# A change to a kernel

A Trainium2 kernel in raw Bass. Each change is traced through the code before it is run; then its result is given, and at the end why.

## The inputs

From the reference program:

~~~python
D_MODEL = 2048
BATCH = 1
SEQ = 256
DEPTH = 2
N_MIXERS = 2
HEAD_DIM = 128
MIX_WIDTH = D_MODEL
N_MEM_HEADS = 4
N_MIX_HEADS = (MIX_WIDTH - N_MEM_HEADS * HEAD_DIM) // HEAD_DIM
N_KV_GROUPS = 2
HEADS_PER_GROUP = N_MIX_HEADS // N_KV_GROUPS
N_MEM = 256
Q_BLOCK = 128
CMP_LEN = 32
CMP_STRIDE = 16
CMP_HIDDEN = 2 * HEAD_DIM
SEL_BLOCK = 64
N_SEL = 16
WINDOW = 512
N_BRANCH = 3
D_FF = 5632
CONV_WIDTH = 3
ROPE_THETA = 10000.0
NORM_EPS = 1e-6
SB_COLS = 3 * N_MIX_HEADS * HEAD_DIM + N_MEM_HEADS * HEAD_DIM
NSA_COLS = (N_MIX_HEADS * HEAD_DIM + 6 * N_KV_GROUPS * HEAD_DIM
            + N_BRANCH * N_MIX_HEADS + N_MEM_HEADS * HEAD_DIM)
kernel_name = "hybrid_stickbreak_nsa_memory_convffn"
_drawn_inputs = setup_inputs
def setup_inputs(seed: int = 0) -> dict:
    key = jax.random.key(seed)
    ks = jax.random.split(key, 16)
    f32 = jnp.float32
    n_sb = len(range(0, DEPTH, N_MIXERS))
    n_nsa = len(range(1, DEPTH, N_MIXERS))
    def normal(k, shape, scale):
        return jax.random.normal(k, shape, f32) * scale
    positions = (jax.random.randint(ks[2], (BATCH, 1), 0, 4096, dtype=jnp.int32)
                 + jnp.arange(SEQ, dtype=jnp.int32)[None, :])
    return {
        "x": normal(ks[0], (BATCH, SEQ, D_MODEL), 1.0),
        "mem": normal(ks[1], (BATCH, N_MEM, D_MODEL), 1.0),
        "positions": positions,
        "norm_g": 1.0 + normal(ks[3], (DEPTH, 5, D_MODEL), 0.05),
        "w_in_sb": normal(ks[4], (n_sb, D_MODEL, SB_COLS), D_MODEL ** -0.5),
        "w_in_nsa": normal(ks[5], (n_nsa, D_MODEL, NSA_COLS), D_MODEL ** -0.5),
        "cmp_pe": normal(ks[6], (n_nsa, 2, CMP_LEN, HEAD_DIM), 0.1),
        "cmp_w1": normal(ks[7], (n_nsa, 2, CMP_LEN * HEAD_DIM, CMP_HIDDEN), (CMP_LEN * HEAD_DIM) ** -0.5),
        "cmp_w2": normal(ks[8], (n_nsa, 2, CMP_HIDDEN, HEAD_DIM), CMP_HIDDEN ** -0.5),
        "w_mem_kv": normal(ks[9], (DEPTH, D_MODEL, 2 * N_MEM_HEADS * HEAD_DIM), D_MODEL ** -0.5),
        "w_o": normal(ks[10], (DEPTH, MIX_WIDTH, D_MODEL), MIX_WIDTH ** -0.5),
        "w_ffn_gate": normal(ks[11], (DEPTH, D_MODEL, D_FF), D_MODEL ** -0.5),
        "w_ffn_up": normal(ks[12], (DEPTH, D_MODEL, D_FF), D_MODEL ** -0.5),
        "ffn_conv_w": normal(ks[13], (DEPTH, CONV_WIDTH, D_FF), CONV_WIDTH ** -0.5),
        "ffn_conv_b": normal(ks[14], (DEPTH, D_FF), 0.01),
        "w_ffn_down": normal(ks[15], (DEPTH, D_FF, D_MODEL), D_FF ** -0.5),
    }
def setup_inputs(seed=0):
    import zlib
    import numpy as np
    out = dict(_drawn_inputs(seed))
    spreads = {}
    factors = {'ffn_conv_b': 7.036}
    for name, (base, spread) in spreads.items():
        noise = np.random.default_rng([zlib.crc32(name.encode()), seed]).standard_normal(out[name].shape)
        drawn = base * np.exp(spread * noise) if base else spread * noise
        out[name] = __import__('jax').numpy.asarray(drawn.astype(out[name].dtype))
    for name, factor in factors.items():
        out[name] = (out[name] * factor).astype(out[name].dtype)
    return out
~~~

## The kernel

This version passes the check below. Parts that the changes do not touch are left out, as marked.

~~~python
import itertools
from contextlib import ExitStack
import numpy as np
import concourse.bass as bass
from concourse import mybir
F32 = mybir.dt.float32
F32R = mybir.dt.float32r
BF16 = mybir.dt.bfloat16
I32 = mybir.dt.int32
ACT = mybir.ActivationFunctionType
ALU = mybir.AluOpType
AX_X = mybir.AxisListType.X
P = 128
T = 256
D = 2048
DT = D // P
DFF = 5632
FT = DFF // P
W = 512
# ... lines 20 to 27 left out
RING = 4
LEAD = 3
PAIRS = DFF // W
# ... lines 31 to 40 left out
class Chunk:
    def __init__(self, name, w, ci, x, banks, kts=range(0, DT, 2), kind="wide", gate=None):
        self.name, self.w, self.ci, self.x, self.banks = name, w, ci, x, banks
        self.kts, self.kind, self.gate = list(kts), kind, gate
# ... lines 45 to 48 left out
class Plan:
# ... lines 50 to 60 left out
    def run(self, c):
        for p in range(len(c.kts)):
            self.put(c, p)
    def at(self, name, p=-1, off=0):
# ... lines 65 to 68 left out
def schedule():
# ... lines 70 to 77 left out
    for i, n in enumerate(names):
        s.run(s.chunk(n, "in0", i, "h", (0, 1) if i % 2 == 0 else (2, 3), gate=("h", 0) if i == 0 else None))
    def projection(l):
        order = [12, 14, 0, 2, 4, 6, 8, 10]
        cs = [s.chunk(f"o{l}{c}", f"out{l}", c, "o", (0, 1) if c % 2 == 0 else (2, 3),
                      kts=order if c < 2 else range(0, DT, 2), gate=("o", l) if c < 2 else None) for c in range(4)]
# ... lines 84 to 88 left out
    def ffn(l):
# ... lines 90 to 92 left out
        for c in range(4):
            s.run(s.chunk(f"d{l}{c}", f"down{l}", c, "mid", (0, 1) if c % 2 == 0 else (2, 3), kts=range(0, FT, 2),
# ... lines 95 to 100 left out
    s.put(s.chunk("gates", "gates", 0, "h", (4,), kts=[0], kind="gates"), 0)
    cmp = [s.chunk(f"cmp{k}", "cmp", k, "blk", (5 - k,), kts=range(0, CMP_LEN, 4), kind="cmp") for k in range(2)]
    cmps = [(c, p) for c in cmp for p in range(8)]
    n = 0
    for i, name in enumerate(("kskw", "vsvw", "qm1", "qa")):
# ... lines 106 to 115 left out
    cs = [s.chunk(f"o1{c}", "out1", c, "o", (2, 3) if c % 2 == 0 else (0, 1),
                  kts=order if c < 2 else range(0, DT, 2), gate=("o", 1) if c < 2 else None) for c in range(4)]
# ... lines 118 to 123 left out
    at, do = s.at, s.do
    def stage(name, turn, dest, banks=(6, 7), rope=0, scale="h", apart=1):
        k = len(s.staged)
        s.staged.append((name, banks, dest, rope, scale))
# ... lines 128 to 141 left out
    def post(k, names, feeds):
        last = at(names[3])
        for c, n in enumerate(names if k == 1 else names[:3]):
# ... lines 145 to 176 left out
    for q, t in enumerate((1, 2, 5, 9)):
# ... lines 178 to 201 left out
    for h, t in enumerate(heads):
# ... lines 203 to 276 left out
PLAN = schedule()
def build(nc, A):
    with ExitStack() as ctx:
        def sb(name, shape, dt=F32, stack=ctx):
            return stack.enter_context(nc.sbuf_tensor(name, shape, dt))
        def sem(name):
            return ctx.enter_context(nc.semaphore(name))
        views = itertools.count()
        def region(tensors):
            v = next(views)
            with ExitStack() as over:
                return [sb(f"{n}_{v}", s, dt, over) for n, s, dt in tensors]
        sb("front", [P, 96])
        x = sb("x", [P, 2, D])
        xT, = region([("xT", [P, DT, 2, T], F32)])
        _, y = region([("h_front", [P, DT, T], F32), ("y", [P, 4, 2, W], F32)])
        row_h, mem_a, mem_b = region([("row_h", [P, D], F32), ("mem_a", [P, 4, T], F32), ("mem_b", [P, 4, T], F32)])
        h = sb("h", [P, DT, 2, T], F32R)
        raw = [sb(f"raw{k}", [P, 2 * W]) for k in range(RING)]
        hi = [sb(f"hi{k}", [P, 2 * W], F32R) for k in range(RING)]
        lo = [sb(f"lo{k}", [P, 2 * W], F32R) for k in range(RING)]
        mem_c, = region([("mem_c", [P, 4, T], F32)])
        st = sb("st", [P, 2, 2, W])
        vcmp, hs, ehid, eg, hidp = region([
            ("vcmp", [P, GROUPS, P], F32), ("hs", [P, 2, 2, 2 * NC], F32), ("ehid", [P, 3, 4 * NC], F32),
            ("eg", [P, 2, 3 * HEADS], F32), ("hidp", [P, T], F32)])
        mem_d, = region([("mem_d", [P, 4, T], F32)])
        cv = sb("cv", [P, 2, W])
        mf = sb("mf", [P, 2, W])
# ... lines 306 to 318 stand in the diff
        _, _, kT, kc, vc = region([
            ("o_a", [P, DT, 2, T], F32R), ("q4_a", [P, 2, 4, T], F32), ("kT", [P, GROUPS, 2, T + 16], F32),
            ("kc", [P, GROUPS, T], F32), ("vc", [P, GROUPS, T], F32)])
        blk0, blk1, blkf0, blkf1, gt = region([
            ("blk0", [P, CMP_LEN, 4 * NC], F32R), ("blk1", [P, CMP_LEN, 4 * NC], F32R),
            ("blkf0", [P, CMP_LEN, 2 * NC], F32), ("blkf1", [P, CMP_LEN, 2 * NC], F32), ("gt", [P, T], F32)])
        common = [("gap", [P, 64], F32), ("km", [P, MEM_HEADS, T], F32), ("vm", [P, 2, W], F32), ("qm", [P, MEM_HEADS, T], F32),
                  ("pm", [P, 2, T], F32), ("ptm", [P, 2, T], F32)]
        (amem, memT, _, km, vm, qm, pm, ptm, v4, ab, rl, sph, spl, aw, row0) = region(
            [("amem", [P, DT, 2, T], F32R), ("memT", [P, DT, T], F32), *common, ("v4", [P, 2, 2, W], F32),
             ("ab", [P, 384], F32), ("rl", [P, 384], F32), ("sph", [P, 384], F32R), ("spl", [P, 384], F32R), ("aw", [P, 384], F32),
             ("row0", [P, D], F32)])
        shadow = [("o_b", [P, DT, 2, T], F32R), ("memT_b", [P, DT, T], F32)] + [(n + "_b", s, d) for n, s, d in common]
        (v1, cosf, sinf, ropeD, w2, pe, ps0, ps1, psc, pts, ptw, G) = region(
            shadow + [("v1", [P, 2, W], F32), ("cosf", [P, 2, P], F32), ("sinf", [P, 2, P], F32),
                      ("ropeD", [P, 2, 2, W], F32), ("w2", [P, 2, 2, P], F32),
                      ("pe", [P, 2, CMP_LEN], F32), ("ps0", [P, 2, P], F32), ("ps1", [P, 2, T], F32),
                      ("psc", [P, 2, 16], F32), ("pts", [P, W], F32), ("ptw", [P, W], F32),
                      ("G", [P, HEADS, 6], F32)])[len(shadow):]
        row2, = region(shadow + [("v1_c", [P, 2, W], F32), ("row2", [P, D], F32)])[len(shadow) + 1:]
        ang, red, tmp = region(shadow + [("v1_d", [P, 2, W], F32), ("cos_d", [P, 2, P], F32), ("sin_d", [P, 2, P], F32),
                                         ("ang", [P, P], F32), ("red", [P, P], F32), ("tmp", [P, P], F32)])[-3:]
        msq, = region(shadow + [("msq", [P, 2, 4 * T], F32)])[len(shadow):]
        sb("region", [P, FT, 2, T], F32R)
        blk, blkf = [blk0, blk1], [blkf0, blkf1]
        quarters = [[memT[:, 4 * q:4 * q + 4, :] for q in range(4)], [m[:] for m in (mem_a, mem_b, mem_c, mem_d)]]
        rows = [row0, row_h, row2, row_h]
        operand = {"h": h, "amem": amem, "o": o, "mid": mid}
        B = [ctx.enter_context(nc.psum_tensor(f"bank{b}", [P, W], F32)) for b in range(8)]
        landed = [sem(f"landed{k}") for k in range(RING)]
        hi_done, lo_done, piece_done = sem("hi_done"), sem("lo_done"), sem("piece_done")
        staged, roped = sem("staged"), sem("roped")
        turned, copied, kept = sem("turned"), sem("copied"), sem("kept")
        xturned, xhi_done, h_done = sem("xturned"), sem("xhi_done"), sem("h_done")
        mhi_done, mlo_done = sem("mhi_done"), sem("mlo_done")
# ... lines 354 to 360 stand in the diff
        conv_step, conv_done, silu_done, mf_done = sem("conv_step"), sem("conv_done"), sem("silu_done"), sem("mf_done")
        s_taps, s_shift, mturned = sem("s_taps"), sem("s_shift"), sem("mturned")
        rxp_ready, rxp_done = sem("rxp_ready"), sem("rxp_done")
        midhi_done, mid_done = sem("midhi_done"), sem("mid_done")
        ms_ready, mb_ready, me_ready, mp_ready, mt_ready, mpt_ready, mv_ready, mo_done = (sem(n) for n in (
            "ms_ready", "mb_ready", "me_ready", "mp_ready", "mt_ready", "mpt_ready", "mv_ready", "mo_done"))
        z_ready, abs_ready, ln_ready, sp_ready, c_ready, a_ready = (sem(n) for n in (
            "z_ready", "abs_ready", "ln_ready", "sp_ready", "c_ready", "a_ready"))
        neg_done = sem("neg_done")
        pv_ready, ho_done = sem("pv_ready"), sem("ho_done")
        ns_ready, nb0_ready, nb1_ready, ne0_ready, ne1_ready, np_ready, nt_ready, npt_act, npt_dve = (sem(n) for n in (
            "ns_ready", "nb0_ready", "nb1_ready", "ne0_ready", "ne1_ready", "np_ready", "nt_ready", "npt_act", "npt_dve"))
        gt_done, gtT_done, gexp_done, g_done = sem("gt_done"), sem("gtT_done"), sem("gexp_done"), sem("g_done")
        win_done, blkhi_done, blk_done = sem("win_done"), sem("blkhi_done"), sem("blk_done")
        hid_evac, hidT_done, hexp_done, hs_done = sem("hid_evac"), sem("hidT_done"), sem("hexp_done"), sem("hs_done")
        cmpm_done, cmp_done = sem("cmpm_done"), sem("cmp_done")
        ang_done, sin_done, cos_done, trig_done = sem("ang_done"), sem("sin_done"), sem("cos_done"), sem("trig_done")
        s_gains, s_small, s_x = sem("s_gains"), sem("s_small"), [sem(f"s_x{t}") for t in range(2)]
        s_xt = [sem(f"s_xt{q}") for q in range(4)]
        s_mem = [sem(f"s_mem{q}") for q in range(4)]
        s_first, s_first_mem, s_second_mem, warm_set = (sem(n) for n in ("s_first", "s_first_mem", "s_second_mem", "warm_set"))
        first_whi, first_wlo, first_mhi, first_mlo = (sem(n) for n in ("first_whi", "first_wlo", "first_mhi", "first_mlo"))
        s_row, s_l1, s_out = sem("s_row"), sem("s_l1"), sem("s_out")
        act_step, dve_step, pool_step = sem("act_step"), sem("dve_step"), sem("pool_step")
        ident = cst[:, C_IDENT:C_IDENT + P]
        identb, stick_mask = msk[:, M_IDENT:M_IDENT + P], msk[:, M_STICK:M_STICK + P]
        causal_mask = msk[:, M_CAUSAL:M_CAUSAL + P]
        def col(c):
            return cst[:, c:c + 1]
        SMALL = 16 * 2
        L1_LOADS = 16 * 3
        TICKS = len(PLAN.pieces)
        APART = {t: name for name in ("o03", "o13", "d13") for t in PLAN.chunks[name].ticks[-RING:]}
        NORMS = [0, 2, 3, 5, 7]
        FEED_GAIN = [(0, 0), (0, 2), (1, 0), (1, 2)]
        ROPED = [k for k, v in enumerate(PLAN.staged) if v[3]]
        PARTS = {k: sum(v[3] for v in PLAN.staged[:k + 1]) for k in ROPED}
        COPIED = [k for k, v in enumerate(PLAN.staged) if v[2] != "ffn"]
        ON_PE = [k for k in COPIED if PLAN.staged[k][0] not in BY_BLOCKS]
        FFN = [k for k, v in enumerate(PLAN.staged) if v[2] == "ffn"]
        def kv_piece(c, p):
            return A[c.w][c.ci] if c.kind == "gates" else A[c.w][c.ci, c.kts[p] // (4 if c.kind == "cmp" else 2)]
        def size(c):
            return DT * 3 * HEADS if c.kind == "gates" else 2 * W
        def steps(engine, tick):
            return PLAN.steps[engine].get(tick, ())
        def half(t):
            return slice(t * P, (t + 1) * P)
        def scale_of(scale):
            return {"m": rmem, "h": rx, "p": rxp}[scale]
# ... lines 411 to 422 left out
        def _(sp_):
            def load(n):
                c, p = PLAN.pieces[n]
                k = n % RING
                if n == 0:
                    sp_.dma_start(raw[0][:, 0:W], kv_piece(c, p)[:, 0:W]).then_inc(s_first, 16)
                    sp_.dma_start(memT[:, 0:1, :], A["memT"][:, 0:1, :]).then_inc(s_first_mem, 16)
                    sp_.dma_start(raw[0][:, W:2 * W], kv_piece(c, p)[:, W:2 * W]).then_inc(landed[0], 16)
                    sp_.dma_start(memT[:, 1:2, :], A["memT"][:, 1:2, :]).then_inc(s_second_mem, 16)
                    return
                if n >= RING:
                    sp_.wait_ge(lo_done, n - RING + 1)
                sp_.dma_start(raw[k][:, 0:size(c)], kv_piece(c, p)).then_inc(landed[k], 16)
            def load_mem(l, q):
                if l:
                    sp_.wait_ge(mf_done, 2 * PAIRS)
                    sp_.wait_ge(piece_done, PLAN.at(f"u0.{PAIRS - 1}") + 1)
                if (l, q) == (0, 0):
                    sp_.dma_start(memT[:, 2:4, :], A["memT"][:, 2:4, :]).then_inc(s_mem[q], 16)
                else:
                    sp_.dma_start(quarters[l][q], A["memT"][:, 4 * q:4 * q + 4, :]).then_inc(s_mem[q], 16)
            def load_xt(q):
                sp_.dma_start(xT[:, 4 * q:4 * q + 4, 1, :], A["xT"][:, 4 * q:4 * q + 4, :]).then_inc(s_xt[q], 16)
            def load_x(t):
                sp_.dma_start(x[:, t, :], A["x"][:, t, :]).then_inc(s_x[t], 16)
            def gain_row(k):
                if k in (1, 3):
                    sp_.wait_ge(piece_done, PLAN.at(f"u{k // 2}.{PAIRS - 1}") + 1)
                elif k == 2:
                    sp_.wait_ge(roped, PARTS[ROPED[-1]])
                sp_.dma_start(rows[k][:], A["post_gains"][k]).then_inc(s_row, 16)
            def small1():
                sp_.wait_ge(piece_done, PLAN.at("d03") + 1)
                sp_.dma_start(pos[:], A["positions"]).then_inc(s_l1, 16)
                sp_.dma_start(w2[:], A["cmp_w2"]).then_inc(s_l1, 16)
                sp_.dma_start(pe[:], A["cmp_pe"]).then_inc(s_l1, 16)
            def taps_row(n, part):
                l, i = divmod(n, PAIRS)
                if i:
                    sp_.wait_ge(conv_done, n)
                else:
                    sp_.wait_ge(y_gain, 8 * (2 * l + 1))
                rs_ = slice(2 - 2 * part, 4 - 2 * part)
                sp_.dma_start(taps[:, rs_, :], A["taps"][l, i][:, rs_, :]).then_inc(s_taps, 16)
            def shift(n):
                k = FFN[2 * n]
                sp_.wait_ge(staged, 2 * k + 2)
                for p0, p1 in ((0, P - 16), (P - 16, P - 1)):
                    sp_.dma_start(st[p0 + 1:p1 + 1, (k + 1) % 2, :, :], st[p0:p1, k % 2, :, :]).then_inc(s_shift, 16)
                sp_.dma_start(st[0:1, (k + 1) % 2, :, :], A["zeros"]).then_inc(s_shift, 16)
            does = {"gain_row": gain_row, "load_mem": load_mem, "load_xt": load_xt, "load_x": load_x, "small1": small1, "taps": taps_row, "shift": shift}
            for n in range(TICKS):
                load(n)
                for step, args in steps("sp", n):
                    does[step](*args)
            for t in range(2):
                for c in range(4):
                    sp_.wait_ge(x_new, 8 * 3 + 4 * t + c + 1)
                    sp_.dma_start(A["out"][:, t, c * W:(c + 1) * W], x[:, t, c * W:(c + 1) * W]).then_inc(s_out, 16)
            sp_.wait_ge(s_out, 16 * 8)
        @block.tensor
        def _(pe_):
            mm, tr = nc.tensor.matmul, nc.tensor.transpose
            bank_read = {}
            def take(b, by, value):
                if b in bank_read:
                    pe_.wait_ge(*bank_read[b])
                bank_read[b] = (by, value)
            def add(out, lhsT, rhs, first=False, last=True):
                return mm(out, lhsT, rhs, start=first, stop=last, skip_group_check=True)
            where_staged = {v[0]: k for k, v in enumerate(PLAN.staged)}
            where_kept = {v[0]: k for k, v in enumerate(PLAN.direct)}
            def take_banks(c):
                for t, b in enumerate(c.banks):
# ... lines 497 to 500 left out
                    else:
                        n = 4 * (2 * int(c.name[1]) + (c.name[0] == "d")) + int(c.name[2])
                        take(b, y_sq if t and c.name not in ("o03", "o13") else y_gain, 2 * n + 2)
            def wide(c, p, n):
                if p == 0:
                    take_banks(c)
                kt0 = c.kts[p]
# ... lines 508 to 518 left out
                k, u = n % RING, operand[c.x]
                for q in range(2):
                    w_hi, w_lo = (w[k][:, q * W:(q + 1) * W] for w in (hi, lo))
                    first, last = p == 0 and q == 0, p == len(c.kts) - 1 and q == 1
                    if c.gate and c.gate[0] == "o" and kt0 < HEADS:
                        pe_.wait_ge(ho_done, HEADS * c.gate[1] + kt0 + q + 1)
                    if (n, q) == (0, 1):
                        pe_.wait_ge(lo_done, 1)
                        pe_.wait_ge(mlo_done, 1)
                    for t in range(2):
                        out, kt = B[c.banks[t]][:, :], kt0 + q
                        add(out, u[:, kt, 0, half(t)], w_hi, first, False)
                        add(out, u[:, kt, 0, half(t)], w_lo, False, False)
                        m = add(out, u[:, kt, 1, half(t)], w_hi, False, last)
# ... lines 533 to 543 stand in the diff
                    return m
                if n == c.ticks[-RING]:
                    for i in range(RING):
# ... lines 547 to 553 stand in the diff
                for q in range(2):
                    w_hi, w_lo = (w[k][:, q * W:(q + 1) * W] for w in (hi, lo))
                    pe_.wait_ge(*((xhi_done, 8 * f + 1) if q else (xhi_first, f // 2 + 1)))
                    for t in range(2):
                        add(B[c.banks[t]][:, :], h[:, q, 0, half(t)], w_hi, q == 0, False)
                        add(B[c.banks[t]][:, :], h[:, q, 0, half(t)], w_lo, False, False)
                    pe_.wait_ge(*((h_done, 8 * f + 1) if q else (h_first, f // 2 + 1)))
                    for t in range(2):
                        m = add(B[c.banks[t]][:, :], h[:, q, 1, half(t)], w_hi, False, False)
                m.then_inc(piece_done, 1)
            def gates(c, p, n):
                b, k = c.banks[0], n % RING
                take(b, gt_done, 1)
                out = B[b][0:3 * HEADS, 0:T]
                for kt in range(DT):
                    at = slice(kt * 3 * HEADS, (kt + 1) * 3 * HEADS)
                    add(out, hi[k][:, at], h[:, kt, 0, :], kt == 0, False)
                    add(out, hi[k][:, at], h[:, kt, 1, :], False, False)
                    m = add(out, lo[k][:, at], h[:, kt, 0, :], False, kt == DT - 1)
                m.then_inc(piece_done, 1)
            def compress(c, p, n):
                b, k = c.banks[0], n % RING
# ... lines 576 to 579 left out
                for q in range(4):
                    at = slice(q * T, (q + 1) * T)
                    add(out, blk[c.ci][:, 4 * p + q, :], hi[k][:, at], p == 0 and q == 0, False)
                    m = add(out, blk[c.ci][:, 4 * p + q, :], lo[k][:, at], False, p == 7 and q == 3)
                m.then_inc(piece_done, 1)
# ... lines 585 to 593 left out
            def turnx(f, j):
                pe_.wait_ge(x_new, 8 * (f - 1) + (j + 1 if j < 2 else j // 2 * 2 + 2))
# ... lines 596 to 603 left out
            def turn(k):
                name, banks, dest, rope, _ = PLAN.staged[k]
# ... lines 606 to 609 left out
                for i, b in enumerate(banks):
# ... lines 611 to 668 left out
            def stickC(hd):
                s, at = hd // 4 % 2, slice(hd % 4 * P, (hd % 4 + 1) * P)
# ... lines 671 to 732 left out
            def nsaC(hd):
# ... lines 734 to 741 left out
                vs, vw = (slice((2 * b + g) * P, (2 * b + g + 1) * P) for b in range(2))
# ... lines 743 to 751 left out
            pe_.wait_ge(idle_set, 1)
            for _ in range(5):
                add(B[7][:, 0:T], st[:, 0, 0, 0:P], st[:, 0, 0, 0:T], True)
            for n, (c, p) in enumerate(PLAN.pieces):
# ... lines 756 to 766 left out
        def _(act_):
# ... lines 768 to 776 left out
            def first_pieces():
                act_.wait_ge(s_first, 16)
                act(hi[0][:, 0:W], raw[0][:, 0:W], ACT.Copy).then_inc(first_whi, 1)
# ... lines 780 to 783 left out
                act(hi[0][:, W:2 * W], raw[0][:, W:2 * W], ACT.Copy).then_inc(hi_done, 1)
                act_.wait_ge(s_second_mem, 16)
                act(amem[:, 1, 0, :], memT[:, 1, :], ACT.Copy, scale=gains[:, 0, 2, 1:2]).then_inc(mhi_done, 1)
            def round_piece(n):
# ... lines 788 to 792 left out
                if n >= RING:
                    act_.wait_ge(piece_done, n - RING + 1)
                act(hi[k][:, 0:w], raw[k][:, 0:w], ACT.Copy).then_inc(hi_done, 1)
            def feed_mem(l, j):
# ... lines 797 to 800 left out
                if l:
                    act_.wait_ge(piece_done, PLAN.at("d03", 7) + 1)
# ... lines 803 to 807 left out
            def mem_square(q):
# ... lines 809 to 811 left out
                act(msq[:, min(q, 1), :], quarters[0][q].rearrange("p k t -> p (k t)"), ACT.Square).then_inc(msq_act, 1)
# ... lines 813 to 837 left out
            def xsq(f, c):
# ... lines 839 to 841 left out
                else:
                    act_.wait_ge(x_new, 8 * (f - 1) + 2 * c + 2)
                for t in range(2):
                    if c:
                        act_.wait_ge(x_sq, 8 * f + 2 * (c - 1) + t + 1)
                    act(mf[:, t, :], x[:, t, c * W:(c + 1) * W], ACT.Square, accum_out=xs[:, t, c:c + 1])\
# ... lines 848 to 851 left out
            def evac(k):
# ... lines 853 to 862 left out
                act_.wait_ge(piece_done, c.last + 1)
                if k >= 2 and PLAN.staged[k - 2][0] in BY_BLOCKS:
                    act_.wait_ge(copied, 2 * COPIED.index(k - 2) + 2)
                for t in range(2):
                    act(st[:, k % 2, t, :], B[c.banks[t]][:, :], ACT.Copy, scale=scale_of(scale)[:, t:t + 1])\
                        .then_inc(staged, 1)
            def keep(k):
# ... lines 870 to 878 left out
                act_.wait_ge(piece_done, c.last + 1)
                for t in range(2):
                    act(to[:, t, :], B[c.banks[t]][:, :], ACT.Copy, scale=scale_of(scale)[:, t:t + 1])\
                        .then_inc(kept, 1)
            def ychunk(k, i):
                c = PLAN.chunks["od"[k % 2] + f"{k // 2}{i}"]
                n = 4 * k + i
                if i:
                    act_.wait_ge(y_sq, 2 * n)
                act_.wait_ge(piece_done, c.last + 1)
                act(mf[:, 0, :], B[c.banks[0]][:, :], ACT.Square, accum_out=ss[:, 0, i:i + 1]).then_inc(y_sq, 1)
                act_.wait_ge(y_gain, 2 * n + 1)
                act(mf[:, 1, :], B[c.banks[1]][:, :], ACT.Square, accum_out=ss[:, 1, i:i + 1]).then_inc(y_sq, 1)
            def last_square(k, t):
                c = PLAN.chunks[("o03", None, "o13", "d13")[k]]
# ... lines 894 to 903 stand in the diff
                last_square(k, t)
            def last_tile(t):
                last_square(3, t)
                act_.wait_ge(rpost_done, NORMS[3] + t + 1)
                for c in (1, 2, 3):
                    act_.wait_ge(y_gain, 31 + t if c == 3 else 30)
                    act(y[:, c, t, :], y[:, c, t, :], ACT.Copy, scale=rpost[:, t:t + 1]).then_inc(y_scaled, 1)
            def warm(k):
                act(guard[:, 7:8], col(C_EPS), ACT.Sqrt)
            def post(k):
                act_.wait_ge(tot_done, NORMS[k + 1])
                act(root[:], tot[:], ACT.Sqrt, bias=col(C_EPS), scale=1.0 / D).then_inc(root_y, 1)
            def xscale(k, c):
                act_.wait_ge(rpost_done, NORMS[k + 1])
                act_.wait_ge(y_gain, 8 * k + 2 * c + 2)
                for t in range(2):
                    act(y[:, c, t, :], y[:, c, t, :], ACT.Copy, scale=rpost[:, t:t + 1]).then_inc(y_scaled, 1)
            def memA(g):
                act_.wait_ge(mb_ready, g + 1)
                for t in range(2):
                    act(pm[:, t, :], B[4][:, t * T:(t + 1) * T], ACT.Exp, bias=nb[:, t:t + 1], scale=SCALE,
                        accum_out=sums[:, t:t + 1]).then_inc(me_ready, 1)
# ... lines 926 to 955 left out
            def gates():
                act_.wait_ge(piece_done, PLAN.at("gates") + 1)
# ... lines 958 to 967 left out
            def hidden(k):
                act_.wait_ge(piece_done, PLAN.at(f"cmp{k}") + 1)
# ... lines 970 to 973 left out
            def nsaA(hd):
# ... lines 975 to 978 left out
                for k, (dst, src) in enumerate(first):
                    m = act(dst, src, ACT.Exp, bias=nb[:, k:k + 1], scale=SCALE, accum_out=sums[:, k:k + 1])
                m.then_inc(ne0_ready, 1)
                act_.wait_ge(nb1_ready, hd + 1)
                for b in range(2):
                    m = act(ps1[:, b, :], S1[:, b * T:(b + 1) * T], ACT.Exp, bias=nb[:, 4 + b:5 + b], scale=SCALE,
                            accum_out=sums[:, 4 + b:5 + b])
# ... lines 986 to 1000 left out
        def _(dve):
            tt, ts, stt = nc.vector.tensor_tensor, nc.vector.tensor_scalar, nc.vector.scalar_tensor_tensor
# ... lines 1003 to 1009 left out
            nc.vector.memset(st[:, 0, 0, :], 0.0).then_inc(idle_set, 1)
            def memory_rest(kt):
                return stt(amem[:, kt, 1, :], memT[:, kt, :], gains[:, 0, 2, kt:kt + 1], amem[:, kt, 0, :].bitcast(F32),
                           ALU.mult, ALU.subtract)
            def first_pieces():
                dve.wait_ge(first_whi, 1)
                tt(lo[0][:, 0:W], raw[0][:, 0:W], hi[0][:, 0:W].bitcast(F32), ALU.subtract).then_inc(first_wlo, 1)
# ... lines 1017 to 1020 left out
                tt(lo[0][:, W:2 * W], raw[0][:, W:2 * W], hi[0][:, W:2 * W].bitcast(F32), ALU.subtract).then_inc(lo_done, 1)
                dve.wait_ge(mhi_done, 1)
                memory_rest(1).then_inc(mlo_done, 1)
            def split_piece(n):
# ... lines 1025 to 1029 left out
                tt(lo[k][:, 0:w], raw[k][:, 0:w], hi[k][:, 0:w].bitcast(F32), ALU.subtract).then_inc(lo_done, 1)
            def feed_mem(l, j):
# ... lines 1032 to 1034 left out
                for q in range(2):
                    kt = 2 * j + q
                    m = stt(amem[:, kt, 1, :], quarters[l][j // 2][:, kt % 4, :], gains[:, l, 2, kt:kt + 1],
                            amem[:, kt, 0, :].bitcast(F32), ALU.mult, ALU.subtract)
                m.then_inc(mlo_done, 1)
            def mem_square(q):
                if q:
                    dve.wait_ge(msq_act, q + 1)
                    tt(msq[:, 0, :], msq[:, 0, :], msq[:, 1, :], ALU.add).then_inc(msq_done, 1)
# ... lines 1044 to 1046 left out
            def feed_x(j):
                dve.wait_ge(xhi_done, j + 1)
                for q in range(2):
                    kt = 2 * j + q
                    m = stt(h[:, kt, 1, :], xT[:, kt, 1, :], gains[:, 0, 0, kt:kt + 1], h[:, kt, 0, :].bitcast(F32),
                            ALU.mult, ALU.subtract)
                m.then_inc(h_done, 1)
            def turnx(f, j):
                l, g = FEED_GAIN[f]
                for q in range(2):
# ... lines 1057 to 1062 left out
                    m = stt(ordered(f, h[:, kt, 1, :]), by_parity(f, B[b][:, c0:c0 + T]),
                            gains[:, l, g // 2, kt:kt + 1], ordered(f, h[:, kt, 0, :].bitcast(F32)), ALU.mult, ALU.subtract)
# ... lines 1065 to 1067 left out
            def rx_inverse(f):
                dve.wait_ge(x_sq, 8 * (f + 1))
                nc.vector.reduce_sum(xtot[:], xs[:], AX_X).then_inc(xtot_done, 1)
                dve.wait_ge(root_x, f + 1)
                nc.vector.reciprocal(rx[:], root[:]).then_inc(rx_done, 1)
                if f == 2:
                    dve.wait_ge(rx_done, f + 1)
                    ts(nrx[:], rx[:], -1.0, None, ALU.mult).then_inc(g_done, 1)
            def turned_copy(k):
                name, banks, dest, rope, _ = PLAN.staged[k]
                for i, b in enumerate(banks):
                    dve.wait_ge(turned, 2 * ON_PE.index(k) + i + 1)
                    two = slice(2 * i, 2 * i + 2)
# ... lines 1081 to 1102 left out
            def rope(k, part):
# ... lines 1104 to 1109 left out
                at, m = slice(h0 * P, (h0 + 2) * P), P // 2
# ... lines 1111 to 1113 left out
                tt(a, u, c, ALU.mult)
                tt(b[:, :, 0:m], u[:, :, m:P], s_[:, :, 0:m], ALU.mult)
                finish(tt(b[:, :, m:P], u[:, :, 0:m], s_[:, :, m:P], ALU.mult))
                tt(u, a, b, ALU.add).then_inc(roped, 1)
            def ychunk(k, i):
                c = PLAN.chunks["od"[k % 2] + f"{k // 2}{i}"]
                n = 4 * k + i
                if i == 0:
                    dve.wait_ge(s_row, 16 * (k + 1))
                row = rows[k][:, i * W:(i + 1) * W]
                dve.wait_ge(piece_done, c.last + 1)
                tt(y[:, i, 1, :], B[c.banks[1]][:, :], row, ALU.mult).then_inc(y_gain, 1)
                dve.wait_ge(y_sq, 2 * n + 1)
# ... lines 1127 to 1139 stand in the diff
            def last_gain(k, t):
                c = PLAN.chunks[("o03", None, "o13", "d13")[k]]
                tt(y[:, 3, t, :], B[c.banks[t]][:, :], rows[k][:, 3 * W:4 * W], ALU.mult).then_inc(y_gain, 1)
            def first_add(k, t, j):
                part = slice(j * T, (j + 1) * T)
                return stt(x[:, t, part], y[:, 0, t, part], rpost[:, t:t + 1], x[:, t, part], ALU.mult, ALU.add)
            def tile(k, t):
                last_norm(k, t)
                for j in range(2):
                    m = first_add(k, t, j)
                    if t:
                        m.then_inc(x_new, 1)
# ... lines 1152 to 1161 stand in the diff
                    tt(at, at, y[:, c, t, :], ALU.add).then_inc(x_new, 1)
            def xadd(k, c):
                if c == 0:
                    dve.wait_ge(rpost_done, NORMS[k + 1])
                    for j in range(2):
                        part = slice(j * T, (j + 1) * T)
                        for t in range(2):
                            m = stt(x[:, t, part], y[:, 0, t, part], rpost[:, t:t + 1], x[:, t, part], ALU.mult, ALU.add)
                        m.then_inc(x_new, 1)
                    return
                for t in range(2):
                    dve.wait_ge(y_scaled, 6 * k + 2 * (c - 1) + t + 1)
                    at = x[:, t, c * W:(c + 1) * W]
                    tt(at, at, y[:, c, t, :], ALU.add).then_inc(x_new, 1)
            def memA(g):
                dve.wait_ge(ms_ready, g + 1)
                finish(nc.vector.reduce_max(mxs[:, 0:2], B[4][:].rearrange("p (t m) -> p t m", t=2), AX_X))
                ts(nb[:, 0:2], mxs[:, 0:2], -SCALE, None, ALU.mult).then_inc(mb_ready, 1)
            def memS(g):
                dve.wait_ge(me_ready, 2 * g + 2)
                finish(nc.vector.reciprocal(rs[:, 0:2], sums[:, 0:2]))
                for t in range(2):
                    m = ts(pm[:, t, :], pm[:, t, :], rs[:, t:t + 1], None, ALU.mult)
                m.then_inc(mp_ready, 1)
            def split_out(k, src, by):
                finish(ts(o[:, k, 0, :], src, 1.0, None, ALU.mult))
                tt(o[:, k, 1, :], src, o[:, k, 0, :].bitcast(F32), ALU.subtract).then_inc(by, 1)
# ... lines 1189 to 1191 left out
            def stickA(hd):
# ... lines 1193 to 1195 left out
                finish(stt(rl[:], ab[:], 1.0 / SCALE, rl[:], ALU.mult, ALU.add))
                finish(ts(sph[:], rl[:], 1.0, None, ALU.mult))
                tt(spl[:], rl[:], sph[:].bitcast(F32), ALU.subtract).then_inc(sp_ready, 1)
# ... lines 1199 to 1201 left out
            def conv(n, part):
                k = FFN[2 * n]
                g, later = st[:, k % 2], st[:, (k + 1) % 2]
                row = [taps[:, r, :].rearrange("p (o f) -> p o f", o=1).broadcast_to((P, 2, W)) for r in range(4)]
# ... lines 1206 to 1208 left out
                if part == 0:
# ... lines 1210 to 1213 left out
                    tt(cv[:], g, row[2], ALU.mult).then_inc(conv_step, 1)
                elif part == 1:
                    after(1)
                    tt(cv[:], cv[:], row[3], ALU.add).then_inc(conv_step, 1)
                elif part == 2:
                    tt(mf[:, 1, :], g[:, 0, :], taps[:, 1, :], ALU.mult).then_inc(conv_step, 1)
                    after(3)
                    tt(cv[:, 1, :], cv[:, 1, :], mf[:, 1, :], ALU.add).then_inc(conv_step, 1)
                elif part == 3:
                    dve.wait_ge(s_shift, 48 * (n + 1))
                    tt(mf[:, 0, :], later[:, 1, :], taps[:, 1, :], ALU.mult).then_inc(conv_step, 1)
                    after(5)
                    tt(cv[:, 0, :], cv[:, 0, :], mf[:, 0, :], ALU.add).then_inc(conv_step, 1)
                elif part == 4:
                    tt(later, later, row[0], ALU.mult).then_inc(conv_step, 1)
                else:
                    after(7)
                    tt(cv[:], cv[:], later, ALU.add).then_inc(conv_done, 1)
            def gateup(n):
                k = FFN[2 * n + 1]
                for t in range(2):
                    dve.wait_ge(silu_done, 2 * n + t + 1)
                    dve.wait_ge(staged, 2 * k + t + 1)
                    tt(mf[:, t, :], st[:, k % 2, t, :], cv[:, t, :], ALU.mult).then_inc(mf_done, 1)
            def turnmid(n, r):
                dve.wait_ge(mf_done, 2 * n + 2)
                made = mf[:].rearrange("p j (f b i) -> p j f b i", b=4, i=32)
# ... lines 1241 to 1246 left out
            def midlo(n):
                l, i = divmod(n, PAIRS)
                for b in range(2):
                    dve.wait_ge(midhi_done, 2 * n + b + 1)
                    kt = 4 * i + 2 * b
                    tt(mid[:, kt:kt + 2, 1, :], cv[:, b, :].rearrange("p (q t) -> p q t", q=2),
                       mid[:, kt:kt + 2, 0, :].bitcast(F32), ALU.subtract).then_inc(mid_done, 1)
            def rxturn(f):
                dve.wait_ge(rxp_ready, f // 2 + 1)
                for t in range(2):
                    at = slice(t * P // 2, (t + 1) * P // 2)
# ... lines 1258 to 1266 left out
            def windows(k):
# ... lines 1268 to 1270 left out
                for g in range(GROUPS):
                    v = u[:, g, :].rearrange("p (c b) -> p b c", b=CMP_STRIDE)
                    for a in range(2):
                        js = slice(a * CMP_STRIDE, (a + 1) * CMP_STRIDE)
                        m = tt(bf[:, js, g * NC:(g + 1) * NC], v[:, :, a:a + NC],
# ... lines 1276 to 1278 left out
                tt(blk[k][:, :, 2 * NC:4 * NC], blkf[k][:], blk[k][:, :, 0:2 * NC].bitcast(F32), ALU.subtract)\
                    .then_inc(blk_done, 1)
            def hidT(k):
# ... lines 1282 to 1284 left out
                tt(hs[:, k, :, :].rearrange("p a b -> p (a b)"), B[5 - k][:, 0:4 * NC], ehid[:, 2, :], ALU.mult)\
# ... lines 1286 to 1292 left out
            def nsaA(hd):
                dve.wait_ge(ns_ready, 2 * hd + 1)
                rm, S0, S1 = nc.vector.reduce_max, B[4], B[5]
                rm(mxs[:, 0:2], S0[:, T:T + 32].rearrange("p (t c) -> p t c", t=2)[:, :, 0:NC], AX_X)
                finish(rm(mxs[:, 2:4], S0[:, 0:T].rearrange("p (b t) -> p b t", b=2), AX_X))
                ts(nb[:, 0:4], mxs[:, 0:4], GUARD, -SCALE, ALU.max, ALU.mult).then_inc(nb0_ready, 1)
                dve.wait_ge(ns_ready, 2 * hd + 2)
                finish(rm(mxs[:, 4:6], S1[:, :].rearrange("p (b t) -> p b t", b=2), AX_X))
                ts(nb[:, 4:6], mxs[:, 4:6], GUARD, -SCALE, ALU.max, ALU.mult).then_inc(nb1_ready, 1)
            def nsaS(hd):
# ... lines 1303 to 1306 left out
                finish(tt(wgt[:, 0:6], rs[:, 0:6], G[:, hd, :], ALU.mult))
                parts = [psc[:, 0, 0:NC], psc[:, 1, 0:NC], ps0[:, 0, :], ps0[:, 1, :], ps1[:, 0, :], ps1[:, 1, :]]
                for k, part in enumerate(parts):
                    m = ts(part, part, wgt[:, k:k + 1], None, ALU.mult)
# ... lines 1311 to 1327 left out
        def _(pool):
            tt, ts = nc.gpsimd.tensor_tensor, nc.gpsimd.tensor_scalar
# ... lines 1330 to 1337 left out
            def angles():
# ... lines 1339 to 1341 left out
                for t in range(2):
                    finish(ts(ang[:, t * m:(t + 1) * m], cst[:, C_FREQ:C_FREQ + m], posf[:, t:t + 1], None, ALU.mult))
                finish(ts(tmp[:], ang[:], float(1 / (2 * np.pi)), None, ALU.mult))
                finish(ts(red[:], tmp[:], MAGIC, None, ALU.add))
                finish(ts(tmp[:], red[:], MAGIC, None, ALU.subtract))
                for part in TWO_PI_PARTS:
                    finish(ts(red[:], tmp[:], part, None, ALU.mult))
                    finish(tt(ang[:], ang[:], red[:], ALU.subtract))
                ts(red[:], ang[:], 3.1415925, -3.1415925, ALU.min, ALU.max).then_inc(ang_done, 1)
                pool.wait_ge(sin_done, 1)
                ts(sinf[:, :, 0:m], sinf[:, :, m:P], -1.0, None, ALU.mult).then_inc(trig_done, 1)
# ... lines 1353 to 1357 left out
def kernel(x, mem, positions, norm_g, w_in_sb, w_in_nsa, cmp_pe, cmp_w1, cmp_w2, w_mem_kv, w_o,
# ... lines 1359 to 1362 left out
    def wide(w):
        k, n = w.shape
        return w.reshape(k // T, 2, P, n // W, W).transpose(3, 0, 2, 1, 4).reshape(n // W, k // T, P, 2 * W)
# ... lines 1366 to 1391 left out
    arrays = {"in0": wide(np.concatenate(
        [sbw[:, 3 * mix:]] + [w[:, i * W:(i + 1) * W] for i in range(3) for w in (q, k, v)], 1))}
    kv = GROUPS * P
    nsa = w_in_nsa[0]
    parts = {n: nsa[:, mix + j * kv:mix + (j + 1) * kv] for j, n in enumerate(("kc", "vc", "ks", "vs", "kw", "vw"))}
# ... lines 1397 to 1413 left out
    arrays["taps"] = np.broadcast_to(taps.reshape(2, 4, PAIRS, W).transpose(0, 2, 1, 3)[:, :, None], (2, PAIRS, P, 4, W))
    arrays["zeros"] = np.zeros((1, 2, W), np.float32)
# ... lines 1416 to 1429 left out
~~~

## The check

Each version is built for the chip and then run in the instruction-level simulator with its race detector on. The run must end, and the outputs must be finite and agree with the reference within bounds. A version can fail by a data race, a semaphore race, a deadlock, NaN or inf, wrong values, a read of memory that it has not written, or a refusal by the build. The simulator fills memory that was never written with NaN and refuses most reads of bytes that still belong to an earlier tile.

## Change 1, to the kernel above

~~~diff
--- before.py
+++ after.py
@@ -306,13 +306,13 @@
         cst = sb("cst", [P, C_COLS])
         msk = sb("msk", [P, M_COLS], BF16)
         gains = sb("gains", [P, 2, 3, DT])
-        ss, xs = sb("ss", [P, 2, 4]), sb("xs", [P, 2, 4])
+        ss, xs = sb("ss", [P, 2, 8]), sb("xs", [P, 2, 4])
         tot, xtot, root, rpost, rx, rxp, rmem, nrx = (sb(n, [P, 2]) for n in (
             "tot", "xtot", "root", "rpost", "rx", "rxp", "rmem", "nrx"))
         mxs, nb, sums, guard, rs, wgt = (sb(n, [P, 8]) for n in ("mxs", "nb", "sums", "guard", "rs", "wgt"))
         neg = sb("neg", [P, 2 * P], F32R)
         pos, posf = sb("pos", [P, 2], I32), sb("posf", [P, 2])
-        sb("line", [P, 88])
+        sb("line", [P, 80])
         mid, = region([("mid", [P, FT, 2, T], F32R)])
         _, taps = region([("mid_front", [P, FT - 4, 2, T], F32R), ("taps", [P, 4, W], F32)])
         o, q4, k4 = region([("o", [P, DT, 2, T], F32R), ("q4", [P, 2, 4, T], F32), ("k4", [P, 2, 4, T], F32)])
@@ -354,7 +354,7 @@
         msq_act, msq_done, msum_done, mroot_done, rmem_done = (sem(n) for n in (
             "msq_act", "msq_done", "msum_done", "mroot_done", "rmem_done"))
         y_sq, y_gain, root_y, rpost_done = sem("y_sq"), sem("y_gain"), sem("root_y"), sem("rpost_done")
-        tile0_done, idle_set = sem("tile0_done"), sem("idle_set")
+        tile0_done, half_done, idle_set = sem("tile0_done"), sem("half_done"), sem("idle_set")
         xhi_first, h_first = sem("xhi_first"), sem("h_first")
         tot_done, y_scaled, x_new = sem("tot_done"), sem("y_scaled"), sem("x_new")
         x_sq, xtot_done, root_x, rx_done = sem("x_sq"), sem("xtot_done"), sem("root_x"), sem("rx_done")
@@ -533,11 +533,11 @@
                 m.then_inc(piece_done, 1)
             def apart(c, p, n):
                 u = operand[c.x]
-                def tile(t, n, p):
+                def tile(t, n, p, cols=slice(0, W)):
                     k = n % RING
                     for q in range(2):
-                        w_hi, w_lo = (w[k][:, q * W:(q + 1) * W] for w in (hi, lo))
-                        out, kt = B[c.banks[t]][:, :], c.kts[p] + q
+                        w_hi, w_lo = (w[k][:, q * W + cols.start:q * W + cols.stop] for w in (hi, lo))
+                        out, kt = B[c.banks[t]][:, cols], c.kts[p] + q
                         add(out, u[:, kt, 0, half(t)], w_hi, False, False)
                         add(out, u[:, kt, 0, half(t)], w_lo, False, False)
                         m = add(out, u[:, kt, 1, half(t)], w_hi, False, p == len(c.kts) - 1 and q == 1)
@@ -547,7 +547,11 @@
                         pe_.wait_ge(lo_done, n + i + 1)
                         m = tile(0, n + i, p + i)
                     m.then_inc(tile0_done, 1)
-                tile(1, n, p).then_inc(piece_done, 1)
+                if p < len(c.kts) - 1:
+                    tile(1, n, p).then_inc(piece_done, 1)
+                    return
+                tile(1, n, p, slice(0, T)).then_inc(half_done, 1)
+                tile(1, n, p, slice(T, W)).then_inc(piece_done, 1)
             def first_feed(c, n):
                 take_banks(c)
                 f, k = c.gate[1], n % RING
@@ -894,10 +898,13 @@
                 n = NORMS[k] + t + 1
                 act_.wait_ge(y_sq, 8 * k + 6)
                 if t:
+                    act_.wait_ge(half_done, (1, None, 2, 3)[k])
+                    act(mf[:, 1, 0:T], B[c.banks[1]][:, 0:T], ACT.Square, accum_out=ss[:, 1, 3:4])
                     act_.wait_ge(piece_done, c.last + 1)
+                    act(mf[:, 1, T:W], B[c.banks[1]][:, T:W], ACT.Square, accum_out=ss[:, 1, 4:5]).then_inc(y_sq, 1)
                 else:
                     act_.wait_ge(tile0_done, (1, None, 2, 3)[k])
-                act(mf[:, t, :], B[c.banks[t]][:, :], ACT.Square, accum_out=ss[:, t, 3:4]).then_inc(y_sq, 1)
+                    act(mf[:, 0, :], B[c.banks[0]][:, :], ACT.Square, accum_out=ss[:, 0, 3:4]).then_inc(y_sq, 1)
                 act_.wait_ge(tot_done, n)
                 act(root[:, t:t + 1], tot[:, t:t + 1], ACT.Sqrt, bias=col(C_EPS), scale=1.0 / D).then_inc(root_y, 1)
             def tile(k, t):
@@ -1127,13 +1134,15 @@
                 tt(y[:, i, 0, :], B[c.banks[0]][:, :], row, ALU.mult).then_inc(y_gain, 1)
             def post(k):
                 dve.wait_ge(y_sq, 8 * (k + 1))
-                nc.vector.reduce_sum(tot[:], ss[:], AX_X).then_inc(tot_done, 1)
+                nc.vector.reduce_sum(tot[:], ss[:, :, 0:4], AX_X).then_inc(tot_done, 1)
                 dve.wait_ge(root_y, NORMS[k + 1])
                 nc.vector.reciprocal(rpost[:], root[:]).then_inc(rpost_done, 1)
             def last_norm(k, t):
                 n = NORMS[k] + t + 1
                 dve.wait_ge(y_sq, 8 * k + 7 + t)
-                nc.vector.reduce_sum(tot[:, t:t + 1], ss[:, t, :], AX_X).then_inc(tot_done, 1)
+                nc.vector.reduce_sum(tot[:, t:t + 1], ss[:, t, 0:4 + t], AX_X).then_inc(tot_done, 1)
+                if k == 3:
+                    last_gain(3, t)
                 dve.wait_ge(root_y, n)
                 nc.vector.reciprocal(rpost[:, t:t + 1], root[:, t:t + 1]).then_inc(rpost_done, 1)
                 dve.wait_ge(rpost_done, n)
@@ -1152,10 +1161,7 @@
                 last_gain(k, t)
             def last_tile(t):
                 last_norm(3, t)
-                for j in range(2):
-                    m = first_add(3, t, j)
-                m.then_inc(x_new, 1)
-                last_gain(3, t)
+                stt(x[:, t, 0:W], y[:, 0, t, :], rpost[:, t:t + 1], x[:, t, 0:W], ALU.mult, ALU.add).then_inc(x_new, 1)
                 for c in (1, 2, 3):
                     dve.wait_ge(y_scaled, 18 + 3 * t + c)
                     at = x[:, t, c * W:(c + 1) * W]
~~~

### Trace

1. The diff, hunk by hunk.
- SBUF: `ss` grows from `[P, 2, 4]` to `[P, 2, 8]`, and the spacer `line` shrinks from 88 to 80 floats.
- Semaphores: `half_done` is new.
- PE `apart`: `tile` takes `cols`, and on the last piece of a chunk tile 1 is issued as columns 0:256 (`half_done`), then 256:512 (`piece_done`). It touches `B[c.banks[1]]`.
- ACT `last_square`: for t = 1 it makes two Squares, over 0:256 into `ss[:, 1, 3:4]` and over 256:512 into `ss[:, 1, 4:5]`. For t = 0 it is unchanged.
- DVE `post` sums `ss[:, :, 0:4]`. `last_norm` sums `ss[:, t, 0:4 + t]` and, for k = 3, runs `last_gain(3, t)` before the `root_y` wait.
- DVE `last_tile`: one 512-column `stt` replaces two 256-column ones, and its later `last_gain` is gone.

2. Space. `ss` was 2*4*4 = 32 bytes and is now 64. `line` was 352 bytes and is now 320. The sum is unchanged, so `mid` and everything after `line` keep their addresses. The tensors between them move by 32 bytes, which keeps 4-byte alignment. This closes.

3. Are unwritten `ss` elements read? `post` reads slots 0..3, as before. `last_norm(k, 0)` reads 0:4. `last_norm(k, 1)` reads 0:5, whose slot 4 comes from the second Square. Slots 5..7, and slot 4 of t = 0, are never read. The DVE sum for t = 1 waits `y_sq` >= 8k+8, and that increment is on the second Square. The first Square carries no increment, but ACT is a strict FIFO by the Trainium skill's TensorE page, and the second Square follows it. The two write different `mf` halves and different `ss` elements. Overwriting `ss[:, 1, 3:5]` for a later k comes after `last_square`'s earlier `tot_done` wait. This closes.

4. Counts. `o03` and `o13` use `range(0, DT, 2)`, which has 8 pieces, so the last is p = 7. `d13` uses `range(0, FT, 2)`, 22 pieces, so the last is p = 21. Each of the three chunks reaches the new tail once: `half_done` goes 1, 2, 3. The ACT waits are `(1, None, 2, 3)[k]` for k = 0, 2, 3, which match. `piece_done` still gains one per piece: three early returns and one on the upper half. `y_sq` still gains one per t. No wait is left without its increment.

5. PE arithmetic of the split. For q = 1 and cols 256:512, `q * W + cols.start : q * W + cols.stop` is 768:1024, and the output is `B[...][:, 256:512]`. For cols 0:256 it is 512:768 into 0:256. Each half gets six matmuls over the same kt and kt+1 as before. None passes `start` true, so no `first_mm` clears the bank's bits and the first half keeps its sum. The values are right if nothing disturbs the accesses.

6. DVE order for k = 3. `last_gain(3, t)` now follows the `y_sq` wait 24+7+t, which is the completion of the last Square of that tile, so DVE reads the bank after ACT has finished with it. `y_gain` reaches 31 and 32 in the same order, and ACT's `y_gain` wait `31 + t` is met earlier than before. For t = 0, DVE reads `banks[0]` while PE writes `banks[1]`: different banks. This closes.
The new `stt` writes all 512 columns of `x` and gives one `x_new`. The old pair also gave one, on its second instruction. `rpost` is protected by the kept `rpost_done` wait. The output waits at 8*3 + 4t + c + 1 still match.

7. What is PE doing when ACT starts its new first Square? The lines are:
`tile(1, n, p, slice(0, T)).then_inc(half_done, 1)`
`tile(1, n, p, slice(T, W)).then_inc(piece_done, 1)`
and on ACT `wait_ge(half_done, ...)`, then the Square of `B[c.banks[1]][:, 0:T]`.
The `half_done` increment is on the sixth matmul of the lower half. Six more matmuls follow on PE with no wait before them, writing `B[c.banks[1]][:, 256:512]`. The only wait of ACT on those six is `piece_done`, after the first Square. Nothing orders the first Square against the upper-half matmuls.

8. Do disjoint columns make that safe? Each `B[b]` is `[P, 512]` fp32, 2 KiB per partition, exactly one bank. Both accesses span all four quadrants. The Trainium skill's PSUM page says that a TensorE write and a ScalarE read in one bank and quadrant at once raise a collision even when their columns are disjoint, and that guarding must be by bank and quadrant, not address. So byte-disjointness does not close it.

9. Can ACT be late enough to miss the window? `tile0_done` fires before the tile 1 work of all four pieces of the ring: three full pieces of six 512-column matmuls each, then the lower half. During that time ACT does the tile 0 Square and waits for `tot_done`, a short DVE reduction, then does a Sqrt. Other steps on ACT are in lines left out, but on these lines ACT is likely already waiting when `half_done` rises. The overlap with six 256-column matmuls is then real, and no semaphore excludes it in any case.

10. How do the untouched lines treat the bank? `ychunk` has ACT wait `y_gain` 2n+1 before reading `banks[1]` and DVE wait `y_sq` 2n+1 before reading `banks[0]`, keeping even two readers apart. Tile 0's early Square reads `banks[0]` while PE writes `banks[1]`. The new Square is the printed place where a reader enters the bank that PE is still writing. `o03` meets it first, with banks (2, 3): bank 3.

11. Weighing. Space, counts, accumulator slots, arithmetic and the moved gain all close. What remains is the ACT read of bank 3, columns 0:256, unordered with the PE writes of bank 3, columns 256:512, met first at the end of `o03` and again at `o13` and `d13`. The forecast is a PSUM bank conflict, reported as a data race. The remaining doubt is whether the detector judges by bank or by bytes.

Verdict before the run: it fails with a data race (chance of passing: 10 in 100).

### Result

The version failed with a data race.

~~~text
PsumBankConflict: PSUM bank conflict (core 0): Activation READ(bank3) and the earlier PE WRITE(bank3) both use PSUM bank 3, partitions 0-31, and nothing orders them: the earlier instruction is PE instruction #1731 and engine Activation is only synchronized with PE instructions through #1725.
Prior Instruction I-3887 :  PE Matmult out=[dt.float32@bank3_set+256:[[512, 128], [1, 256]]] in=[dt.float32r@hi3_set+768:[[1024, 128], [1, 256]], dt.float32r@o_8_set+8064:[[8192, 128], [1, 128]]] start_tensor_calc=False stop_tensor_calc=True tile_size=(128, 128) tile_position=(0, 0)  update:S[piece_done]++1
Current Instruction I-13961 : ACT Activation wait:S[half_done]>=1 out=[dt.float32@mf_set+512:[[1024, 128], [1, 256]], dt.float32@ss_set+11:[[16, 128], [1, 1]]] in=[dt.float32@bank3_set:[[512, 128], [1, 256]], 0, 1, 0] func=ActivationFunctionType.Square 
~~~

## Why change 1 failed

Another version passed the same check. Against the failing version (the hunks that bear on the fault; 6 others are left out):

~~~diff
--- before.py
+++ after.py
@@ -354,7 +354,7 @@
         msq_act, msq_done, msum_done, mroot_done, rmem_done = (sem(n) for n in (
             "msq_act", "msq_done", "msum_done", "mroot_done", "rmem_done"))
         y_sq, y_gain, root_y, rpost_done = sem("y_sq"), sem("y_gain"), sem("root_y"), sem("rpost_done")
-        tile0_done, half_done, idle_set = sem("tile0_done"), sem("half_done"), sem("idle_set")
+        tile0_done, idle_set = sem("tile0_done"), sem("idle_set")
         xhi_first, h_first = sem("xhi_first"), sem("h_first")
         tot_done, y_scaled, x_new = sem("tot_done"), sem("y_scaled"), sem("x_new")
         x_sq, xtot_done, root_x, rx_done = sem("x_sq"), sem("xtot_done"), sem("root_x"), sem("rx_done")
@@ -533,11 +534,11 @@
                 m.then_inc(piece_done, 1)
             def apart(c, p, n):
                 u = operand[c.x]
-                def tile(t, n, p, cols=slice(0, W)):
+                def tile(t, n, p):
                     k = n % RING
                     for q in range(2):
-                        w_hi, w_lo = (w[k][:, q * W + cols.start:q * W + cols.stop] for w in (hi, lo))
-                        out, kt = B[c.banks[t]][:, cols], c.kts[p] + q
+                        w_hi, w_lo = (w[k][:, q * W:(q + 1) * W] for w in (hi, lo))
+                        out, kt = B[c.banks[t]][:, :], c.kts[p] + q
                         add(out, u[:, kt, 0, half(t)], w_hi, False, False)
                         add(out, u[:, kt, 0, half(t)], w_lo, False, False)
                         m = add(out, u[:, kt, 1, half(t)], w_hi, False, p == len(c.kts) - 1 and q == 1)
@@ -547,11 +548,7 @@
                         pe_.wait_ge(lo_done, n + i + 1)
                         m = tile(0, n + i, p + i)
                     m.then_inc(tile0_done, 1)
-                if p < len(c.kts) - 1:
-                    tile(1, n, p).then_inc(piece_done, 1)
-                    return
-                tile(1, n, p, slice(0, T)).then_inc(half_done, 1)
-                tile(1, n, p, slice(T, W)).then_inc(piece_done, 1)
+                tile(1, n, p).then_inc(piece_done, 1)
             def first_feed(c, n):
                 take_banks(c)
                 f, k = c.gate[1], n % RING
@@ -898,13 +895,10 @@
                 n = NORMS[k] + t + 1
                 act_.wait_ge(y_sq, 8 * k + 6)
                 if t:
-                    act_.wait_ge(half_done, (1, None, 2, 3)[k])
-                    act(mf[:, 1, 0:T], B[c.banks[1]][:, 0:T], ACT.Square, accum_out=ss[:, 1, 3:4])
                     act_.wait_ge(piece_done, c.last + 1)
-                    act(mf[:, 1, T:W], B[c.banks[1]][:, T:W], ACT.Square, accum_out=ss[:, 1, 4:5]).then_inc(y_sq, 1)
                 else:
                     act_.wait_ge(tile0_done, (1, None, 2, 3)[k])
-                    act(mf[:, 0, :], B[c.banks[0]][:, :], ACT.Square, accum_out=ss[:, 0, 3:4]).then_inc(y_sq, 1)
+                act(mf[:, t, :], B[c.banks[t]][:, :], ACT.Square, accum_out=ss[:, t, 3:4]).then_inc(y_sq, 1)
                 act_.wait_ge(tot_done, n)
                 act(root[:, t:t + 1], tot[:, t:t + 1], ACT.Sqrt, bias=col(C_EPS), scale=1.0 / D).then_inc(root_y, 1)
             def tile(k, t):
~~~

The cause is the pair `tile(1, n, p, slice(0, T)).then_inc(half_done, 1)` and `tile(1, n, p, slice(T, W)).then_inc(piece_done, 1)`, together with ACT's `act_.wait_ge(half_done, ...)` before `act(mf[:, 1, 0:T], B[c.banks[1]][:, 0:T], ACT.Square, ...)`. `half_done` sits on the sixth lower-half matmul, and six upper-half matmuls follow. The message agrees: Activation is synchronised through PE #1725, and the conflicting write is #1731, six later. The wait value 1 identifies chunk `o03`, whose `banks[1]` is bank 3, and `ss_set+11` (8 + 3) is `ss[:, 1, 3:4]`, the output of the first Square. The columns are disjoint (0:256 read, 256:512 written), but both lie in bank 3.

The deciding rule is on the PSUM page, and the message applies it: accesses by two engines must be ordered per bank and 32-partition quadrant, not per address.

The repair deletes `half_done`, makes tile 1 one full-width group again, and lets the only Square of tile 1 follow `act_.wait_ge(piece_done, c.last + 1)`. That cures the fault by ordering the read after all the writes. The six other hunks are not printed.

A chip would be harmed when the two overlap. The page reports `PSUM_COLLISION`, status 1004 and mostly wrong data for the reader, also at disjoint columns. No chip run of this kernel is shown.

The trace in hindsight. Steps 7 and 8 decided it: six unordered upper-half matmuls, and a collision rule that counts bank and quadrant. Step 10 named `o03` and bank 3, as the message does. One detail is false: step 11 places all three chunks in bank 3, but `o13` takes `(2, 3) if c % 2 == 0 else (0, 1)` with c = 3, so its `banks[1]` is bank 1. Only `o03` and `d13` use bank 3, and the finding for `o03` does not change. The recount gives 32 to 64 bytes against 352 to 320, pieces p = 7 and p = 21, `half_done` 1, 2, 3, and columns 768:1024. The result settles step 11's doubt: the detector judges by bank. Step 9 called a real overlap likely while other ACT steps are left out; the finding did not need it, since the missing order is enough. That `o13` and `d13` would fail the same way was not run. Whether the early `last_gain(3, t)` closed in step 6 stays in the passing version is not shown in the printed hunks.

To carry over. When a matmul output is split by columns so that another engine can start on the first part, check whether both parts share a PSUM bank and quadrant. If they do, the reader must be ordered with every write to that bank and quadrant, even though the columns are disjoint.
